# A change to a kernel

A Trainium2 kernel in raw Bass. Each change is traced through the code before it is run; then its result is given, and at the end why.

## The inputs

From the reference program:

~~~python
D_MODEL = 1024
BATCH = 1
SEQ = 128
DEPTH = 2
DEC_BATCH = 1
DEC_SEQ = 512
PAST_LEN = 128
GRID_W = 64
HEAD_DIM = 64
A_HEADS = 8
A_KV_HEADS = 2
WINDOW = 128
ATTN_BLOCK = 128
B_HEADS = 4
CONV_W = 5
GDN_CHUNK = 64
C_HEADS = 4
HGRN_CHUNK = 64
D_A = A_HEADS * HEAD_DIM
D_KV = A_KV_HEADS * HEAD_DIM
D_B = B_HEADS * HEAD_DIM
D_C = C_HEADS * HEAD_DIM
D_MIX = D_A + D_B + D_C
D_IN = (D_A + 2 * D_KV) + (4 * D_B + 4 * B_HEADS) + 5 * D_C
D_FF = 2816
N_EXPERTS = 8
TOP_K = 2
EXPERT_FF = 1024
ROPE_THETA = 10000.0
NORM_EPS = 1e-5
MASK_VALUE = -1e30
TINY = 1e-30
F32 = jnp.float32
kernel_name = 'hybrid_flow_backbone_step'
~~~

The reference program's inputs, by name, type and shape:

~~~text
x_prompt: float32 [1, 128, 1024]
x_sample: float32 [1, 512, 1024]
cache_k: float32 [1, 2, 128, 2, 64]
cache_v: float32 [1, 2, 128, 2, 64]
state_gdn: float32 [1, 2, 2, 4, 64, 64]
state_hgrn: float32 [1, 2, 2, 4, 64, 64]
c: float32 [1, 1024]
c_ctx: float32 [1024]
w_mod: float32 [2, 1024, 6144]
b_mod: float32 [2, 6144]
w_in: float32 [2, 1024, 3088]
conv_w: float32 [2, 5, 768]
attn_sink: float32 [2, 8]
gdn_a_log: float32 [2, 2, 4]
gdn_dt_bias: float32 [2, 2, 4]
gdn_norm_w: float32 [2, 64]
hgrn_lb: float32 [2, 2, 256]
hgrn_norm_w: float32 [2, 64]
w_out: float32 [2, 1024, 1024]
ln_g: float32 [2, 2, 1024]
ln_b: float32 [2, 2, 1024]
ffn_w1: float32 [1, 1024, 2816]
ffn_w3: float32 [1, 1024, 2816]
ffn_w2: float32 [1, 2816, 1024]
moe_router: float32 [1, 1024, 8]
moe_router_b: float32 [1, 8]
moe_w1: float32 [1, 8, 1024, 1024]
moe_w3: float32 [1, 8, 1024, 1024]
moe_w2: float32 [1, 8, 1024, 1024]
~~~

## The kernel

This version passes the check below. Parts that the changes do not touch are left out, as marked.

~~~python
from contextlib import ExitStack
import numpy as np
import concourse.bass as bass
from concourse import mybir
ALU = mybir.AluOpType
ACT = mybir.ActivationFunctionType
F32 = mybir.dt.float32
F16 = mybir.dt.float16
AX_X = mybir.AxisListType.X
P = 128
D = 1024
KT = D // P
LAT = 512
CTX = 128
NT = LAT + CTX
TT = NT // P
DEPTH = 2
HD = 64
# ... lines 19 to 22 left out
CONV = 5
PADW = NT + 6
CVW = NT + 2
SLAB = 256
LEV = 7
NEAR = [0, 1, 2, 3, 4, 7]
UNITS = 20
SLOTS = 4
# ... lines 31 to 39 left out
          ("mk", 2 * 8 * P), ("rev", 2 * P), ("am", 5 * P), ("tie", 64), ("mean", 1), ("tile", 17), ("cos", LAT), ("sin", LAT),
          ("zero", D), ("near", 2 * 6 * 32)]
CONST_AT = {}
_at = 0
for _n, _w in _WIDTH:
    CONST_AT[_n] = (_at, _w)
    _at += _w
NCONST = _at
# ... lines 48 to 72 left out
    mk = np.zeros((P, 8, P))
# ... lines 74 to 83 left out
    mk = np.stack([mk, mk[::-1, :, ::-1]], 1)[:, :, NEAR].reshape(4, 32, 2, 6, 4, 32)
# ... lines 85 to 87 left out
    before = np.where(b >= a, 0.0, -1e30)
    after = np.where(b <= a, 0.0, -1e30)
# ... lines 90 to 94 left out
def chunk(d, n):
    return 4 if n == 4 else (n if d == 0 else 3 - n)
def cv_col(c):
    return c * P + (2 if c == 4 else 0)
# ... lines 99 to 108 left out
def psum_plan():
# ... lines 110 to 113 left out
    for l in range(DEPTH):
# ... lines 115 to 119 left out
        for x in range(len(units)):
# ... lines 121 to 126 left out
                j.append("O" + units[x - 1])
            if l == 0 and x % 2:
# ... lines 129 to 139 stand in the diff
            j += [f"0:E{u + 1}"] if u + 1 < UNITS else []
            j += [f"1:hk{n + 1}"] if x == 1 and n < 4 else []
# ... lines 142 to 155 left out
    plan, turns, base, turn = {}, [0] * SLOTS, {}, 0
    for n, name in enumerate(names):
        for l, at in loops.items():
            if n == at:
                base[l] = list(turns)
        slot = turn % SLOTS
# ... lines 162 to 189 left out
        for l, at in loops.items():
# ... lines 191 to 207 left out
def backbone_kernel(nc, x_prompt, x_sample, cache_k, cache_v, state_gdn, state_hgrn, c, c_ctx, w_mod, b_mod, w_in,
# ... lines 209 to 211 left out
    PS, PS_BASE = psum_plan()
    WP, WP_BASE, WNAMES, SPLIT, SPLIT_BASE = weight_plan()
# ... lines 214 to 220 left out
    with ctx:
# ... lines 222 to 227 left out
        def over(name, shape, at, dt=F32):
            return nc.alloc_sbuf_tensor_at(name, shape, dt, offset=at)
        ADDR = {}
# ... lines 231 to 235 left out
        arena = sb("arena", [P, KT * NT + 5 * NT])
        extra = sb("extra", [P, 2560])
        PADN, CVN = 6 * PADW, 6 * CVW
        mix = sb("mix", [P, PADN + CVN + 6 * NT + TT * 768])
        wbuf = sb("wbuf", [P, 3, 2048])
        va = sb("va", [P, TT, P])
        cachek = sb("cachek", [P, P])
# ... lines 243 to 247 left out
        SG = sb("SG", [P, 4, P])
# ... lines 249 to 278 left out
        yb = [over("yb0", [P, D], ADDR["modrow"]), over("yb1", [P, D], SPARE)]
        sgate = over("sgate", [P, 2, 256], SPARE + 4096)
        aT = over("aT", [P, 3, 512], ADDR["va"], F16)
# ... lines 282 to 287 stand in the diff
        yg = over("yg", [P, 2, TT, D], ADDR["arena"] + 49152)
        slot_i = over("slot_i", [P, 2, 8], ADDR["gates"] + 512, mybir.dt.int32)
# ... lines 290 to 292 left out
        def mem(t, at, *shape):
            v = t[:, at:at + int(np.prod(shape))]
            if len(shape) == 2:
                return v.rearrange("p (a b) -> p a b", a=shape[0])
            if len(shape) == 3:
                return v.rearrange("p (a b c) -> p a b c", a=shape[0], b=shape[1])
            return v
# ... lines 300 to 306 left out
        ident, blk, rot, am, tie = (cst(n) for n in ("ident", "blk", "rot", "am", "tie"))
# ... lines 308 to 312 left out
        hg, mk, rev = cst("hg", 2, 8), cst("mk", 2, 8), cst("rev", 2)
        inc = hg[:, :, 7]
# ... lines 315 to 325 stand in the diff
        lfd = mem(mix, PADN + CVN + 6 * NT, TT * 512)
        iv = mem(mix, PADN + CVN + 6 * NT + TT * 512, TT, 256)
# ... lines 328 to 333 left out
        counts, tiles, firsts, ends, slotf, tilef = (mem(rts, 936 + 12 * i, n) for i, n in
# ... lines 335 to 348 left out
        lf2 = mem(arena, 0, TT * 512)
        sqb = mem(arena, 0, 4, CVW)
# ... lines 351 to 361 stand in the diff
        AH = [mem(arena, 6656, 8, P), mem(mix, 0, 8, P)]
        QB = [mem(arena, 7680, 4, P), mem(mix, 1024, 4, P)]
        KK = [mem(extra, 0, 2, 256), mem(mix, 1536, 2, 256)]
        KTt = [mem(extra, 512, 4, P), mem(mix, 2048, 4, P)]
        KD = [mem(extra, 1024, 2, 256), mem(mix, 2560, 2, 256)]
# ... lines 367 to 373 stand in the diff
        lbrow = mem(extra, 0, 2, 512)
        rows = mem(extra, 1024, 3, P)
        LA, BETA, ZA, SP, BG, EGL, GC, EGC = (gates[:, i] for i in range(8))
        w_full = [sem(f"w_full{i}") for i in range(3)]
        ps_full = [sem(f"ps_full{i}") for i in range(SLOTS)]
        ps_free = [sem(f"ps_free{i}") for i in range(SLOTS)]
        sg = {n: sem(n) for n in (
            "act_chain dve_chain pool_chain "
            "tab_in x_in rope_in cache_in state_in out_done yt_out rows_clear s_clear w_hi w_lo wr_hi wr_ready "
            "w_scaled mod_ready x_ready hi_ready oa_hi oa_lo om_hi om_lo a_hi a_lo "
            "siluc_ready lb_in lb_exp h_ready pad_zero conv_done conv_silu rope_ready sm_in sm_exp prob_ready "
# ... lines 385 to 391 stand in the diff
        st_full = [sem(f"st_full{i}") for i in range(3 * MQ)]
        xg_in = [sem(f"xg_in{i}") for i in range(2)]
# ... lines 394 to 407 left out
        class Lane:
            def __init__(self, eng, chain):
                self.eng, self.chain, self.made, self.took = eng, chain, {}, {}
            def do(self, ins, to=None):
                s = to or self.chain
                self.made[s] = self.made.get(s, 0) + 1
                ins.then_inc(sg[s], 1)
                self.eng.wait_ge(sg[s], self.made[s])
            def need(self, s, n=1):
                self.took[s] = self.took.get(s, 0) + n
                self.eng.wait_ge(sg[s], self.took[s])
            def full(self, job):
                slot, turn = PS[job]
                self.eng.wait_ge(ps_full[slot], turn + 1)
                return ps[:, slot]
            def free(self, ins, job):
                slot, turn = PS[job]
                ins.then_inc(ps_free[slot], 1)
                self.eng.wait_ge(ps_free[slot], turn + 1)
            def done(self, job):
                slot, turn = PS[job]
                self.eng.wait_ge(ps_free[slot], turn + 1)
        def wpiece(slot, n=256):
# ... lines 431 to 439 left out
        def split_parts(what):
            region, n, _ = split_of(what)
            return parts(region[:, 0:KT * n], KT, n)
        def heads_of(state, f):
# ... lines 444 to 453 stand in the diff
            return P - 1 if d == 0 else 0
        xo = [(x_sample, t * P) for t in range(4)] + [(x_prompt, 0)]
# ... lines 456 to 465 left out
        def _(sp):
            sp.dma_start(const[:, :], table[:, 0:NRES]).then_inc(sg["tab_in"], 16)
            for t in range(TT):
                src, r = xo[t]
                sp.dma_start(xin[:, t, :], src[0, r:r + P, :]).then_inc(sg["x_in"], 16)
            last = [None] * 3
            def freed(slot):
# ... lines 473 to 475 left out
                if what == "ffn":
                    sp.wait_ge(sg["w_lo"], SPLIT_BASE[l] + 3 * (SLABS[l] - 1) + slot + 1)
                elif what.startswith("mod"):
                    bank, turn = PS[f"{l}.mp{what[3:]}"]
                    sp.wait_ge(ps_full[bank], turn + 1)
                else:
                    sp.wait_ge(sg["w_lo"], SPLIT[f"{l}.{what}"] + 1)
            def fetch(name):
                slot, turn = WP[name]
# ... lines 485 to 487 left out
                dst = wpiece(slot)
# ... lines 489 to 496 left out
                elif what.startswith("wo"):
                    src = w_out[l][:, int(what[2]) * 256:int(what[2]) * 256 + 256]
# ... lines 499 to 508 left out
                for o, i in parts:
                    sp.dma_start(o, i).then_inc(w_full[slot], 64 // len(parts))
            def slab(l, w1, w3, w2, i):
                for slot, src, dst in ((0, w1, wpiece(0)), (1, w3, wpiece(1)),
                                       (2, w2, wbuf[:, 2, :].rearrange("p (t n) -> p t n", t=2))):
                    sp.wait_ge(sg["w_lo"], i * 3 + (SPLIT_BASE[l] + slot - 2))
                    sp.dma_start(dst, src).then_inc(w_full[slot], 64)
            for l in range(DEPTH):
                lo = 0 if l == 0 else WNAMES.index("1.qa0")
                for name in WNAMES[lo:WNAMES.index(f"{l}.wo3") + 1]:
                    if name == "0.wo0":
# ... lines 520 to 525 stand in the diff
                            sp.wait_ge(sg["out_done"], OUTS * l)
                        else:
                            sp.wait_ge(sg["s_clear"], 1)
                        for S, st in ((SG, state_gdn), (SH, state_hgrn)):
                            for f in range(2):
                                sp.dma_start(diag(S, f), heads_of(st[0, l], f)).then_inc(sg["state_in"], 16)
# ... lines 532 to 545 left out
            def stage(e, s, p, fresh=None):
                sp.dma_start(staged(s, p), expert(e, s, p), cond=fresh).then_inc(st_full[3 * (s % MQ) + p], 16)
            slot, turn = PS["1.wo7"]
            sp.wait_ge(ps_full[slot], turn + 1)
# ... lines 550 to 552 left out
            sp.wait_ge(sg["tiles_ready"], 1)
            owner, fresh = {}, {}
            for s in range(MS):
                if s + 4 < MS:
# ... lines 557 to 560 left out
                    for p in range(2):
                        sp.wait_ge(sg["m_lo13"], 2 * s + p + 1)
                        stage(bass.ds(owner[j], 1), s + 4, p, fresh[j])
                if 4 <= s + 1 < MS:
                    sp.wait_ge(sg["m_lo2"], s - 2)
# ... lines 566 to 571 left out
            for t in range(TT):
                sp.dma_start(xr[:, t, :], x1_rows[t * P:(t + 1) * P, :]).then_inc(sg["xr_in"], 16)
            for t in range(TT):
                sp.wait_ge(sg["lnb_ready"], t + 1)
                dst, r = yo[t]
                sp.dma_start(dst[0, r:r + P, :], yg[:, 0, t, :]).then_inc(sg["yt_out"], 16)
            sp.wait_ge(sg["yt_out"], 16 * TT)
            sp.wait_ge(sg["out_done"], OUTS * DEPTH)
        @block.gpsimd
        def _(pool):
# ... lines 582 to 588 left out
            def lower(l, what):
                L.need("w_hi")
                _, n, _ = split_of(what)
                L.do(g.tensor_tensor(split_parts(what)[1], wpiece(WP[f"{l}.{what}"][0], n), split_parts(what)[0],
                                     ALU.subtract), "w_lo")
            for l in range(DEPTH):
# ... lines 595 to 599 left out
                pool.dma_start(mem(arena, 4096, 2 * LAT), table[:, NRES:NRES + 2 * LAT]).then_inc(sg["rope_in"], 16)
                pool.dma_start(cachek[:, :], cache_k[0, l].rearrange("t g d -> t (g d)")).then_inc(sg["cache_in"], 16)
# ... lines 602 to 610 left out
                L.need("conv_silu")
                L.need("lf_ready")
# ... lines 613 to 644 stand in the diff
                    for d in range(2):
                        L.do(g.tensor_tensor(lp[n % 2][1][:, d], lf[:, chunk(d, n), d * 256:(d + 1) * 256],
# ... lines 647 to 674 left out
                for S, dst in ((SG, new_sg), (SH, new_sh)):
                    for f in range(2):
                        pool.dma_start(heads_of(dst[0, l], f), diag(S, f)).then_inc(sg["out_done"], 16)
# ... lines 678 to 709 left out
            def rows_of(j):
                pool.dma_start(xg[:, j % 2, :], xs_rows[j * P:(j + 1) * P, :]).then_inc(xg_in[j % 2], 16)
# ... lines 712 to 738 left out
        def _(act):
            L = Lane(act, "act_chain")
            a = nc.scalar
            def copy(dst, src, job=None, scale=1.0):
                ins = a.activation(dst, src, ACT.Copy, scale=scale)
                L.free(ins, job) if job else L.do(ins)
# ... lines 745 to 793 left out
            for l in range(DEPTH):
# ... lines 795 to 881 left out
                for t in range(TT):
                    s = L.full(J(f"kv{t}"))
                    copy(ktok[:, t, :], s[:, 0:256])
                    copy(vtok[:, t, :], s[:, 256:512], J(f"kv{t}"))
# ... lines 886 to 907 stand in the diff
                    for d in range(2):
                        L.do(a.activation(lp[n % 2][0][:, d], lf[:, chunk(d, n), d * 256:(d + 1) * 256], ACT.Copy),
# ... lines 910 to 1108 left out
        def _(dve):
            L = Lane(dve, "dve_chain")
            v_ = nc.vector
            def tt(o, x, y, op, to=None, job=None):
                ins = v_.tensor_tensor(o, x, y, op)
                L.free(ins, job) if job else L.do(ins, to)
            def ts(o, x, s1, op0, s2=None, op1=ALU.bypass, to=None, job=None):
                ins = v_.tensor_scalar(o, x, s1, s2, op0, op1)
                L.free(ins, job) if job else L.do(ins, to)
            def stt(o, x, s, y, op0, op1, to=None, job=None):
                ins = v_.scalar_tensor_tensor(out=o, in0=x, scalar=s, in1=y, op0=op0, op1=op1)
                L.free(ins, job) if job else L.do(ins, to)
# ... lines 1121 to 1165 left out
            for l in range(DEPTH):
# ... lines 1167 to 1258 left out
                def update(S, slot, weight, job, n, tile):
                    for d in range(2):
                        cc = chunk(d, n) * P
                        tt(hT[:, tile:tile + 2, cc:cc + P], hT[:, tile:tile + 2, cc:cc + P],
                           slot[:, d * 256:d * 256 + 256].rearrange("p (r i) -> p r i", r=2), ALU.add)
                    if n == 3:
                        L.free(v_.memset(S[:, :, :], 0.0), job)
                        return
                    for f in range(2):
                        r0, r1 = f * HD, (f + 1) * HD
                        for x in range(4):
                            stt(S[r0:r1, x, r0:r1], S[r0:r1, x, r0:r1], weight(f, x)[r0:r1],
# ... lines 1271 to 1302 stand in the diff
                def weigh_q(u):
                    n, x = divmod(u, 4)
                    d, r = divmod(x, 2)
                    cc = chunk(d, n) * P
# ... lines 1307 to 1315 left out
                def collect(n):
# ... lines 1317 to 1323 left out
                    tt(A[:, 0:3], A[:, 0:3], A[:, 3:6], ALU.add)
                    tt(A[:, 0], A[:, 0], A[:, 1], ALU.add)
# ... lines 1326 to 1332 stand in the diff
                for u in range(UNITS):
                    n, x = divmod(u, 4)
# ... lines 1335 to 1358 left out
                for t in range(4):
                    L.need("r_ready")
                    at = 2 * P + (t // 2) * 2 + l
# ... lines 1362 to 1472 left out
        def _(pe):
            L = Lane(pe, None)
            mm_, tr_ = nc.tensor.matmul, nc.tensor.transpose
            def open_(job):
                slot, turn = PS[job]
                if turn:
                    pe.wait_ge(ps_free[slot], turn)
                return ps[:, slot]
            def close(ins, job):
                ins.then_inc(ps_full[PS[job][0]], 1)
# ... lines 1483 to 1486 left out
            def mm(o, w, x, first=True, last=True):
                return mm_(o, w, x, start=first, stop=last, skip_group_check=True)
            def wide(s, w, x, first, last):
                mm(s[:, 0:LAT], w, x[:, 0:LAT], first, last)
                return mm(s[:, LAT:NT], w, x[:, LAT:NT], first, last)
# ... lines 1492 to 1535 left out
            for l in range(DEPTH):
# ... lines 1537 to 1629 left out
                for t in range(TT):
                    s = open_(J(f"kv{t}"))
                    cc = cv_col(t)
# ... lines 1633 to 1640 left out
                close(ins, J("gate"))
                if l == 0:
# ... lines 1643 to 1725 stand in the diff
                    if (l, n) == (0, 0):
                        L.need("hg_ready")
# ... lines 1728 to 1960 left out
    for i, shape in enumerate(_OUTS):
# ... lines 1962 to 1965 left out
~~~

## The check

Each version is built for the chip and then run in the instruction-level simulator with its race detector on. The run must end, and the outputs must be finite and agree with the reference within bounds. A version can fail by a data race, a semaphore race, a deadlock, NaN or inf, wrong values, a read of memory that it has not written, or a refusal by the build. The simulator fills memory that was never written with NaN and refuses most reads of bytes that still belong to an earlier tile.

## Change 1, to the kernel above

~~~diff
--- before.py
+++ after.py
@@ -129,11 +129,13 @@
                 j.append("*mt" + str(x // 2))
         j.append("O" + units[-1])
         j += [f"l2{t}" for t in range(4)] + [f"kv{t}" for t in range(TT)] + ["gate"]
-        for n in range(5):
-            j += [f"grow{n}", f"brow{n}", f"G{n}", f"KQ{n}"]
-            for v in range(LEV):
-                j += [f"W{n}_{v}"] + ([f"T{n}__{v}"] if 0 < v < LEV - 1 else []) + ([f"TT{n}_{v}"] if v else [])
-            j += [f"uw{n}", f"vn{n}", f"gs{n}"]
+        j += ["1:grow0", "1:rf0", "2:G0", "2:KQ0"]
+        for n in range(6):
+            a, c, s = n + 1 < 5, n < 5, n > 0
+            j += [f"0:c{n}"] * c + [f"1:grow{n + 1}"] * a + [f"0:w{n}_1"] * c + [f"3:vn{n - 1}"] * s
+            j += [f"0:t{n}_1"] * c + [f"1:rf{n + 1}"] * a + [f"0:w{n}_2"] * c + [f"3:gs{n - 1}"] * s
+            j += [f"0:t{n}_2"] * c + [f"2:G{n + 1}"] * a + [f"0:w{n}_3", f"0:t{n}_3"] * c + [f"2:KQ{n + 1}"] * a
+            j += [f"0:{x}{n}_{v}" for v in (4, 5, 6) for x in "wt"] * c + [f"3:uw{n}"] * c
         j += ["1:hk0", "0:E0"]
         for u in range(UNITS):
             n, x = divmod(u, 4)
@@ -282,6 +284,7 @@
         aval = over("aval", [P, 2, 256], ADDR["va"] + 3072)
         a16 = over("a16", [P, 2, 2, 256], ADDR["lbt"], F16)
         id16 = over("id16", [P, P], ADDR["revb"], F16)
+        nearb = over("nearb", [P, 384], ADDR["cachek"])
         rts = over("rts", [P, 1024], ADDR["SG"])
         rowg = over("rowg", [P, 5, D], ADDR["arena"])
         xr = over("xr", [P, TT, D], ADDR["arena"] + 24576)
@@ -315,11 +318,7 @@
         pad = mem(mix, 0, 6, PADW)
         ktok = mem(mix, 0, TT, 256)
         vtok = mem(mix, TT * 256, TT, 256)
-        kd = mem(mix, 2 * TT * 256, 8, HD)
-        qg = mem(mix, 2 * TT * 256 + 512, 4, P)
         cv = mem(mix, PADN, 6, CVW)
-        u_b = mem(mix, PADN + 4 * CVW, 8, HD)
-        wT_b = mem(mix, PADN + 4 * CVW + 512, 4, P)
         gbc = mem(mix, PADN + CVN, 4, NT)
         qc = mem(mix, PADN + CVN + 4 * NT, 2, NT)
         lf = mem(mix, PADN + CVN + 6 * NT, TT, 512)
@@ -351,11 +350,21 @@
         rsb = [mem(arena, 4 * CVW + CVW * i, CVW) for i in range(2)]
         osq = mem(arena, 0, 4, NT)
         orb = [mem(arena, 4 * NT, NT), mem(extra, 0, NT)]
-        EG, DM, LT, T_, Tt, Wb, AT = [mem(arena, 1024 * i, 8, P) for i in range(7)]
-        vb = mem(arena, 7168, 8, HD)
-        kbg = mem(arena, 7680, 8, HD)
-        CS = [mem(extra, 1024 * i, 8, P) for i in range(2)]
-        vnew = mem(extra, 2048, 8, HD)
+        LT = [mem(arena, 1024 * i, 8, P) for i in range(2)]
+        AT = [mem(arena, 2048 + 1024 * i, 8, P) for i in range(2)]
+        DM, KQ = mem(arena, 4096, 8, P), mem(arena, 5120, 8, P)
+        CS = mem(arena, 6144, 5, 8 * 32)
+        LTc = mem(arena, 7424, 2, 4, 32)
+        Wc, W5 = mem(arena, 7680, 8, 32), mem(arena, 7936, 4, 32)
+        TT2 = mem(extra, 0, 2, 8, 32)
+        T64, W6 = mem(extra, 512, 8, 64), mem(extra, 1024, 4, 64)
+        vnew, kb = mem(extra, 1536, 8, HD), mem(extra, 2048, 4, P)
+        wflat = wbuf[:, :, :].rearrange("p a b -> p (a b)")
+        qg = [mem(wflat, 512 * i, 4, P) for i in range(2)]
+        kd, vb, kbg, u_b = ([mem(wflat, 1024 * j + 512 * i, 8, HD) for i in range(2)] for j in range(1, 5))
+        wT_b = [mem(wflat, 5120 + 512 * i, 4, P) for i in range(2)]
+        EGf = mem(mix, 2 * TT * 256, 4, P)
+        ebg = [mem(mix, 2 * TT * 256 + 512 + 4 * i, 4) for i in range(2)]
         Eb = [mem(arena, 1024 * i, 8, P) for i in range(3)]
         QE = [mem(arena, 3072 + 896 * i, 7, P) for i in range(2)]
         KE = [mem(arena, 4864 + 896 * i, 7, P) for i in range(2)]
@@ -367,7 +376,7 @@
         RV = mem(extra, 1536, 2, 256)
         lp = [parts(mem(extra, 2048, 512), 2, 256), parts(mem(mix, 3072, 512), 2, 256)]
         AC = [mem(mix, 3584 + 1536 * i, 6, 8, 32) for i in range(2)]
-        near = mem(mix, 6656, 2, 6, 32)
+        near = mem(nearb, 0, 2, 6, 32)
         ebl = [mem(mix, 7040 + 4 * i, 4) for i in range(3)]
         hg16 = modrow[:, :].bitcast(F16).rearrange("p (d v i) -> p d v i", d=2, v=8)
         rev16 = revb[:, :].bitcast(F16).rearrange("p (d i) -> p d i", d=2)
@@ -385,7 +394,7 @@
             "f_in f_ln lf_ready l2_sq l2_r l2_ready ab_in ab_exp la_ready g_ready "
             "eg_ready dm_in dm_exp vk_ready cs_ready t_ready "
             "hg_ready lp_hi lp_lo kk_exp kk_ready kd_ready qe_ready ke_ready ah_ready o_zero o_sq r_ready o_ready "
-            "near_in ah_clear z_ready sq_ready rstd_ready xn_ready v_in v_exp "
+            "near_in lt_ready ltc_ready cs0_ready at_ready t64_clear t64_ready tt_ready t5_act t6_act ah_clear z_ready sq_ready rstd_ready xn_ready v_in v_exp "
             "g2_out zero_in id_ready x1_first x1_out picked_ready slots_ready tiles_ready gates_ready xs_out "
             "m_hi13 m_lo13 m_hi2 m_lo2 m_xt m_xhi m_xlo m_up m_silu m_act m_ahi m_alo m_turn m_at "
             "m_down m_yact m_ydve row_in xr_in yg_in mix_ready lnv_ready lnr_ready lnx_ready lng_ready lnb_ready").split()}
@@ -444,10 +453,10 @@
             return state.rearrange("d (r f) k v -> f k (d r) v", f=2)[f]
         def diag(S, f):
             return S[f * HD:(f + 1) * HD, :, f * HD:(f + 1) * HD]
-        def per_half(v, f):
-            return v[:, 4 * f:4 * f + 4].rearrange("p (d r) i -> p d r i", d=2)
         def per_dir(v, d):
-            return v.rearrange("p (f e r) i -> p f e r i", f=2, e=2)[:, :, d]
+            return v[:, 4 * d:4 * d + 4].rearrange("p (f r) i -> p f r i", f=2)
+        def early(d, p):
+            return (64 * p, 64 * p + 32) if d == 0 else (64 * p + 32, 64 * p)
         def gate_of(v, d, c):
             return v[:, d, 4 * c:4 * c + 4].rearrange("p (r f) -> p f r", r=2)
         def last_row(d):
@@ -520,6 +529,9 @@
                         blank = table[:, CONST_AT["zero"][0]:CONST_AT["zero"][0] + D]
                         for j in range(MT):
                             sp.dma_start(xs_rows[j * P:(j + 1) * P, :], blank).then_inc(sg["zero_in"], 16)
+                    if name == f"{l}.wo0":
+                        slot, turn = PS[f"{l}.gs4"]
+                        sp.wait_ge(ps_full[slot], turn + 1)
                     fetch(name)
                     if name == f"{l}.kv":
                         if l:
@@ -613,32 +625,44 @@
                 L.do(g.tensor_tensor(sqb, cv[:, 0:4, :], cv[:, 0:4, :], ALU.mult), "l2_sq")
                 L.need("g_ready")
                 L.done(f"{l}.kv4")
-                for n in range(5):
-                    if n:
-                        L.done(f"{l}.gs{n - 1}")
+                L.do(g.memset(T64, 0.0), "t64_clear")
+                def scaled(n):
+                    if n >= 2:
+                        L.full(f"{l}.uw{n - 2}")
+                        L.full(f"{l}.gs{n - 2}")
                     for d in range(2):
                         cc = chunk(d, n)
                         for dst, src, sc in ((vb, vtok, BETA), (kbg, ktok, BG), (kd, ktok, EGL)):
-                            L.do(g.tensor_tensor(per_dir(dst, d), src[:, cc].rearrange("p (r f j) -> p f r j", r=2, f=2),
+                            L.do(g.tensor_tensor(per_dir(dst[n % 2], d),
+                                                 src[:, cc].rearrange("p (r f j) -> p f r j", r=2, f=2),
                                                  gate_of(sc, d, cc).unsqueeze(3).broadcast_to([P, 2, 2, HD]), ALU.mult))
                     L.need("eg_ready")
-                    for f in range(2):
-                        r0, r1 = f * HD, (f + 1) * HD
-                        for d in range(2):
-                            cc = cv_col(chunk(d, n))
-                            L.do(g.tensor_tensor(qg[r0:r1, 2 * d:2 * d + 2, :], cv[r0:r1, 0:2, cc:cc + P],
-                                                 EG[r0:r1, f * 4 + 2 * d:f * 4 + 2 * d + 2, :], ALU.mult),
-                                 "vk_ready" if f and d else None)
-                    L.done(f"{l}.G{n}")
-                    for v in range(LEV):
-                        if v == 2:
-                            L.need("t_ready")
-                        if v > 2:
-                            L.done(f"{l}.TT{n}_{v - 2}")
-                        for f in range(2):
-                            L.do(g.tensor_tensor(per_half(CS[v % 2], f), per_half(LT, f),
-                                                 mk[:, :, v].unsqueeze(2).broadcast_to([P, 2, 2, P]), ALU.mult),
-                                 "cs_ready" if f else None)
+                    for d in range(2):
+                        cc = cv_col(chunk(d, n))
+                        L.do(g.tensor_copy(ebg[n % 2][:, 2 * d:2 * d + 2], EGf[:, 2 * d:2 * d + 2, last_row(d)]))
+                        L.do(g.tensor_tensor(qg[n % 2][:, 2 * d:2 * d + 2, :], cv[:, 0:2, cc:cc + P],
+                                             EGf[:, 2 * d:2 * d + 2, :], ALU.mult), "vk_ready" if d else None)
+                def attend(n):
+                    L.done(f"{l}.KQ{n}")
+                    if n >= 2:
+                        L.full(f"{l}.gs{n - 2}")
+                    L.do(g.tensor_tensor(AT[n % 2], DM, KQ, ALU.mult), "at_ready")
+                scaled(0)
+                attend(0)
+                for n in range(5):
+                    L.need("ltc_ready")
+                    if n:
+                        L.full(f"{l}.w{n - 1}_4")
+                    for v in range(1, 5):
+                        L.do(g.tensor_tensor(CS[:, v].rearrange("p (d m i) -> p d m i", d=2, m=4), LTc,
+                                             near[:, :, v].unsqueeze(2).broadcast_to([P, 2, 4, 32]), ALU.mult), "cs_ready")
+                    if n < 4:
+                        scaled(n + 1)
+                        attend(n + 1)
+                    L.done(f"{l}.t{n}_4")
+                    for b in range(4):
+                        r = slice(32 * b, 32 * b + 32)
+                        L.do(g.tensor_copy(LT[n % 2][r, :, r], TT2[r, 1]), "tt_ready" if b == 3 else None)
                 L.done(f"{l}.gs4")
                 def lower_gates(n):
                     L.need("lp_hi")
@@ -886,22 +910,69 @@
                 s = L.full(J("gate"))[:, 0:80].rearrange("p (d k n) -> p d k n", d=2, k=2)
                 L.do(a.activation(EGC, s[:, :, 0], ACT.Exp))
                 L.do(a.activation(EGL, s[:, :, 1], ACT.Exp), "v_exp")
-                for n in range(5):
-                    if n:
-                        L.done(J(f"gs{n - 1}"))
-                    s = L.full(J(f"grow{n}"))
-                    L.do(a.activation(EG, s.rearrange("p (m i) -> p m i", m=8), ACT.Exp), "eg_ready")
+                act.dma_start(near.rearrange("p d v i -> p (d v i)"),
+                              table[:, CONST_AT["near"][0]:NCONST]).then_inc(sg["near_in"], 16)
+                def decay(n):
                     L.need("dm_in")
                     L.do(a.activation(DM, DM, ACT.Exp), "dm_exp")
-                    for v in range(1, LEV):
-                        j = J(f"W{n}_{v}")
-                        copy(Wb, L.full(j).rearrange("p (m i) -> p m i", m=8), j)
+                def rows_of(n):
+                    j = J(f"rf{n}")
+                    if n:
+                        act.wait_ge(sg["vk_ready"], 5 * l + n)
+                    L.do(a.activation(EGf, L.full(j)[:, 0:512].rearrange("p (m i) -> p m i", m=4), ACT.Exp), "eg_ready")
+                def products(n):
+                    j = J(f"KQ{n}")
+                    if n:
+                        act.wait_ge(sg["at_ready"], 5 * l + n)
+                    copy(KQ.rearrange("p (d f r) i -> p f d (r i)", d=2, f=2),
+                         L.full(j).rearrange("p (f d i) -> p f d i", f=2, d=2), j)
+                def negate(dst, j, m):
+                    s = L.full(j)[:, 0:m * dst.shape[2]].rearrange("p (m i) -> p m i", m=m)
+                    L.free(a.activation(dst, s, ACT.Copy, scale=-1.0), j)
+                rows_of(0)
+                decay(0)
+                products(0)
+                for n in range(5):
+                    L.need("lt_ready")
+                    if n:
+                        act.wait_ge(sg["cs_ready"], 4 * (5 * l + n))
+                    for b in range(4):
+                        r = slice(32 * b, 32 * b + 32)
+                        L.do(a.activation(LTc.rearrange("p d m i -> p (d m) i")[r], LT[n % 2][r, :, r], ACT.Copy),
+                             "ltc_ready" if b == 3 else None)
+                    if n < 4:
+                        decay(n + 1)
+                    negate(Wc, J(f"w{n}_1"), 8)
+                    if n < 4:
+                        rows_of(n + 1)
+                    negate(Wc, J(f"w{n}_2"), 8)
+                    negate(Wc, J(f"w{n}_3"), 8)
+                    if n < 4:
+                        products(n + 1)
+                    negate(Wc, J(f"w{n}_4"), 8)
+                    L.done(J(f"t{n}_4"))
+                    if n == 0:
+                        L.need("t64_clear")
+                    for d in range(2):
+                        for b in range(2):
+                            r = slice(64 * d + 32 * b, 64 * d + 32 * b + 32)
+                            L.do(a.activation(T64[r, 4 * d:4 * d + 4, 32 * b:32 * b + 32], TT2[r, 0, 4 * d:4 * d + 4], ACT.Copy),
+                                 "t64_ready" if (d, b) == (1, 1) else None)
+                    negate(W5, J(f"w{n}_5"), 4)
+                    s = L.full(J(f"t{n}_5")).rearrange("p (m i) -> p m i", i=32)
+                    for p in range(2):
+                        e, z = early(1, p)
+                        L.do(a.activation(LT[n % 2][e:e + 32, 4:8, z:z + 32], s[e:e + 32, 0:4], ACT.Copy))
+                    L.do(a.activation(T64[64:96, 4:8, 32:64], s[64:96, 16:20], ACT.Copy), "t5_act")
+                    negate(W6, J(f"w{n}_6"), 4)
+                    s = L.full(J(f"t{n}_6"))[:, 0:256].rearrange("p (m i) -> p m i", m=4)
+                    L.do(a.activation(LT[n % 2][64:128, 4:8, 0:64], s[64:128], ACT.Copy), "t6_act")
                     s = L.full(J(f"uw{n}"))
-                    copy(u_b, s[:, 0:512].rearrange("p (m i) -> p m i", m=8))
-                    copy(wT_b, s[:, 512:1024].rearrange("p (m i) -> p m i", m=4), J(f"uw{n}"))
+                    if n >= 2:
+                        L.done(J(f"vn{n - 2}"))
+                    copy(u_b[n % 2], s[:, 0:512].rearrange("p (m i) -> p m i", m=8))
+                    copy(wT_b[n % 2], s[:, 512:1024].rearrange("p (m i) -> p m i", m=4), J(f"uw{n}"))
                 L.done(J("gs4"))
-                act.dma_start(near.rearrange("p d v i -> p (d v i)"),
-                              table[:, CONST_AT["near"][0]:NCONST]).then_inc(sg["near_in"], 16)
                 def upper_gates(n):
                     if n >= 2:
                         act.wait_ge(sg["kd_ready"], 5 * l + n - 1)
@@ -1271,32 +1342,88 @@
                                 slot[r0:r1, 512 + x * HD:512 + (x + 1) * HD], ALU.mult, ALU.add,
                                 job=job if (f, x) == (1, 3) else None)
                 L.need("o_zero")
-                for n in range(5):
-                    s = L.full(J(f"grow{n}")).rearrange("p (m i) -> p m i", m=8)
-                    L.need("eg_ready")
+                wide = lambda j: L.full(J(j)).rearrange("p (m i) -> p m i", m=8)
+                both = lambda v: v.rearrange("p (d m) i -> p d m i", d=2)
+                near_of = lambda v: near[:, :, v].unsqueeze(2).broadcast_to([P, 2, 4, 32])
+                def differences(n):
+                    s = wide(f"grow{n}")
+                    if n:
+                        dve.wait_ge(sg["at_ready"], 5 * l + n)
                     for d in range(2):
                         gg = gate_of(GC, d, chunk(d, n)).unsqueeze(3).broadcast_to([P, 2, 2, P])
                         tt(per_dir(DM, d), per_dir(s, d), gg, ALU.subtract, job=J(f"grow{n}") if d else None)
-                    ts(DM, DM, 0.0, ALU.min, to="dm_in")
+                    for d in range(2):
+                        w = am[:, (1 + 2 * d) * P:(2 + 2 * d) * P].unsqueeze(1).broadcast_to([P, 4, P])
+                        stt(DM[:, 4 * d:4 * d + 4], DM[:, 4 * d:4 * d + 4], 0.0, w, ALU.min, ALU.add, to="dm_in" if d else None)
+                def beta_keys(n):
+                    s = L.full(J(f"rf{n}"))[:, 512:1024].rearrange("p (m i) -> p m i", m=4)
+                    dve.wait_ge(sg["eg_ready"], 5 * l + n + 1)
+                    for d in range(2):
+                        cc = cv_col(chunk(d, n))
+                        tt(kb[:, 2 * d:2 * d + 2], cv[:, 2:4, cc:cc + P], s[:, 2 * d:2 * d + 2], ALU.mult,
+                           job=J(f"rf{n}") if d else None)
+                def system(n):
                     L.need("dm_exp")
-                    for f in range(2):
-                        tt(per_half(DM, f), per_half(DM, f), inc.unsqueeze(2).broadcast_to([P, 2, 2, P]), ALU.mult)
-                    eight = lambda j: L.full(J(j)).rearrange("p (m i) -> p m i", m=8)
-                    tt(LT, DM, eight(f"brow{n}"), ALU.mult, job=J(f"brow{n}"))
-                    tt(LT, LT, eight(f"G{n}"), ALU.mult, job=J(f"G{n}"))
-                    tt(AT, DM, eight(f"KQ{n}"), ALU.mult, job=J(f"KQ{n}"))
-                    idb = ident.unsqueeze(1).broadcast_to([P, 8, P])
-                    tt(T_, idb, eight(f"W{n}_0"), ALU.subtract, job=J(f"W{n}_0"))
-                    tt(Tt, idb, CS[0], ALU.subtract, to="t_ready")
-                    for v in range(1, LEV):
-                        if v < LEV - 1:
-                            tt(T_, T_, eight(f"T{n}__{v}"), ALU.subtract, job=J(f"T{n}__{v}"))
-                        tt(Tt, Tt, eight(f"TT{n}_{v}"), ALU.subtract, job=J(f"TT{n}_{v}"))
-                    L.done(J(f"uw{n}"))
-                    s = L.full(J(f"vn{n}"))
-                    tt(vnew, u_b, s[:, 0:512].rearrange("p (m i) -> p m i", m=8), ALU.subtract, job=J(f"vn{n}"))
-                    update(SG, L.full(J(f"gs{n}")), lambda f, x: EG[:, f * 4 + x, last_row(x // 2):last_row(x // 2) + 1],
-                           J(f"gs{n}"), n, 4)
+                    if n >= 2:
+                        L.full(J(f"uw{n - 2}"))
+                    s = L.full(J(f"G{n}")).rearrange("p (f d r i) -> p d f r i", f=2, d=2, r=2)
+                    for d in range(2):
+                        ins = v_.tensor_tensor(per_dir(LT[n % 2], d), per_dir(DM, d), s[:, d], ALU.mult)
+                        if d == 0:
+                            L.do(ins)
+                    ins.then_inc(sg["lt_ready"], 1)
+                    dve.wait_ge(sg["lt_ready"], 5 * l + n + 1)
+                def add(n, v):
+                    j = J(f"t{n}_{v}")
+                    flat = TT2.rearrange("p a m i -> p (a m i)")
+                    tt(flat, flat, L.full(j)[:, 0:512], ALU.add, job=j)
+                dve.wait_ge(sg["near_in"], 16 * (l + 1))
+                differences(0)
+                beta_keys(0)
+                system(0)
+                for n in range(6):
+                    if n < 5:
+                        L.need("ltc_ready")
+                        tt(CS[:, 0].rearrange("p (d m i) -> p d m i", d=2, m=4), LTc, near_of(0), ALU.mult, to="cs0_ready")
+                    if n < 4:
+                        differences(n + 1)
+                    if n < 5:
+                        j = J(f"c{n}")
+                        if n:
+                            L.full(J(f"t{n - 1}_5"))
+                            dve.wait_ge(sg["tt_ready"], 5 * l + n)
+                            dve.wait_ge(sg["t64_ready"], 5 * l + n)
+                        s = L.full(j)[:, 0:256].rearrange("p (m i) -> p m i", m=8)
+                        tt(both(TT2[:, 0]), near_of(5), both(s), ALU.subtract, job=j)
+                        tt(both(TT2[:, 1]), near_of(5), CS[:, 0].rearrange("p (d m i) -> p d m i", d=2, m=4), ALU.subtract,
+                           to="t_ready")
+                    if n:
+                        j = J(f"vn{n - 1}")
+                        tt(vnew, u_b[(n - 1) % 2], L.full(j)[:, 0:512].rearrange("p (m i) -> p m i", m=8), ALU.subtract, job=j)
+                    if n < 5:
+                        add(n, 1)
+                    if n < 4:
+                        beta_keys(n + 1)
+                    if n < 5:
+                        add(n, 2)
+                    if n:
+                        j = J(f"gs{n - 1}")
+                        update(SG, L.full(j), lambda f, y: ebg[(n - 1) % 2][:, y:y + 1], j, n - 1, 4)
+                    if n < 4:
+                        system(n + 1)
+                    if n == 5:
+                        break
+                    add(n, 3)
+                    add(n, 4)
+                    j = J(f"t{n}_5")
+                    s = L.full(j).rearrange("p (m i) -> p m i", i=32)
+                    for p in range(2):
+                        e, z = early(0, p)
+                        L.do(v_.tensor_copy(LT[n % 2][e:e + 32, 0:4, z:z + 32], s[e:e + 32, 0:4]))
+                    L.free(v_.tensor_copy(T64[32:64, 0:4, 0:32], s[32:64, 16:20]), j)
+                    j = J(f"t{n}_6")
+                    s = L.full(j)[:, 0:256].rearrange("p (m i) -> p m i", m=4)
+                    L.free(v_.tensor_copy(LT[n % 2][0:64, 0:4, 64:128], s[0:64]), j)
                 def keys(n):
                     L.need("kk_exp")
                     ts(KK[n % 2], KK[n % 2], -1.0, ALU.mult, 1.0, ALU.add, to="kk_ready")
@@ -1326,7 +1453,6 @@
                     for b in range(4):
                         r = slice(32 * b, 32 * b + 32)
                         tt(AH[n % 2][r, :, r], A[r, 0], A[r, 2], ALU.add, to="ah_ready" if b == 3 else None)
-                dve.wait_ge(sg["near_in"], 16 * (l + 1))
                 L.need("ah_clear")
                 keys(0)
                 weigh_q(0)
@@ -1643,83 +1769,169 @@
                     pe.wait_ge(sg["state_in"], 64)
                 else:
                     pe.wait_ge(sg["state_in"], 128)
-                problems = [(f, d, r) for f in range(2) for d in range(2) for r in range(2)]
+                problems = [(d, f, r) for d in range(2) for f in range(2) for r in range(2)]
+                paired = [(d, f, r) for r in range(2) for d, f in ((0, 0), (1, 1), (0, 1), (1, 0))]
                 L.done(J("gate"))
-                for n in range(5):
-                    def gate_row(v, d, r, f):
-                        at = 4 * chunk(d, n) + 2 * r + f
-                        return v[:, d, at:at + 1].broadcast_to([P, P])
-                    def at(m):
-                        return slice(m * P, (m + 1) * P)
+                def at(m, w=P):
+                    return slice(m * w, (m + 1) * w)
+                def grow(n):
                     s = open_(J(f"grow{n}"))
-                    for m, (f, d, r) in enumerate(problems):
-                        ins = mm(s[:, at(m)], gate_row(LA, d, r, f), inc[:, d])
+                    for m, (d, f, r) in enumerate(problems):
+                        c = 4 * chunk(d, n) + 2 * r + f
+                        ins = mm(s[:, at(m)], LA[:, d, c:c + 1].broadcast_to([P, P]), inc[:, d])
                     close(ins, J(f"grow{n}"))
-                    s = open_(J(f"brow{n}"))
-                    for m, (f, d, r) in enumerate(problems):
-                        ins = mm(s[:, at(m)], gate_row(BETA, d, r, f), ident)
-                    close(ins, J(f"brow{n}"))
-                    for job, first_tile in ((J(f"G{n}"), 2), (J(f"KQ{n}"), 0)):
-                        s = open_(job)
-                        for m, (f, d, r) in enumerate(problems):
-                            cc = cv_col(chunk(d, n))
-                            r0, r1 = f * HD, (f + 1) * HD
-                            ins = mm(s[:, at(m)], cv[r0:r1, 2 + r, cc:cc + P], cv[r0:r1, first_tile + r, cc:cc + P])
-                        close(ins, job)
-                    L.need("cs_ready")
-                    s = open_(J(f"W{n}_0"))
+                def row_factors(n):
+                    s = open_(J(f"rf{n}"))
+                    for i, (v, w) in enumerate(((LA, None), (BETA, ident))):
+                        for x in range(4):
+                            d, r = divmod(x, 2)
+                            for f in range(2):
+                                c = 4 * chunk(d, n) + 2 * r + f
+                                ins = mm(s[f * HD:(f + 1) * HD, i * 512 + x * P:i * 512 + (x + 1) * P],
+                                         v[:, d, c:c + 1].broadcast_to([P, HD]), inc[:, d] if w is None else w)
+                    close(ins, J(f"rf{n}"))
+                def gram(n, job):
+                    if job == "G":
+                        L.done(J(f"rf{n}"))
+                    s = open_(J(f"{job}{n}"))
+                    for d, f, r in paired:
+                        cc = cv_col(chunk(d, n))
+                        h = slice(f * HD, (f + 1) * HD)
+                        ins = mm(s[:, at(4 * f + 2 * d + r)], cv[h, 2 + r, cc:cc + P],
+                                 kb[h, 2 * d + r] if job == "G" else cv[h, r, cc:cc + P])
+                    close(ins, J(f"{job}{n}"))
+                def tiles(s, at_, lhs, rhs):
                     for m in range(8):
-                        ins = mm(s[:, at(m)], CS[0][:, m], ident)
-                    close(ins, J(f"W{n}_0"))
-                    for v in range(1, LEV):
-                        L.need("cs_ready")
-                        if v == 1:
-                            L.need("t_ready")
-                        else:
-                            L.done(J(f"TT{n}_{v - 1}"))
-                        s = open_(J(f"W{n}_{v}"))
-                        for m in range(8):
-                            ins = mm(s[:, at(m)], CS[v % 2][:, m], T_[:, m])
-                        close(ins, J(f"W{n}_{v}"))
-                        L.done(J(f"W{n}_{v}"))
-                        if v < LEV - 1:
-                            s = open_(J(f"T{n}__{v}"))
-                            for m in range(8):
-                                ins = mm(s[:, at(m)], Tt[:, m], Wb[:, m])
-                            close(ins, J(f"T{n}__{v}"))
-                        s = open_(J(f"TT{n}_{v}"))
-                        for m in range(8):
-                            ins = mm(s[:, at(m)], Wb[:, m], Tt[:, m])
-                        close(ins, J(f"TT{n}_{v}"))
-                    L.need("vk_ready")
-                    L.done(J(f"TT{n}_{LEV - 1}"))
-                    s = open_(J(f"uw{n}"))
-                    for m, (f, d, r) in enumerate(problems):
-                        mm(s[:, m * HD:(m + 1) * HD], Tt[:, m], vb[:, m])
-                        x = 2 * d + r
-                        ins = mm(s[f * HD:(f + 1) * HD, 512 + x * P:512 + (x + 1) * P], kbg[:, m], Tt[:, m])
-                    close(ins, J(f"uw{n}"))
+                        for b in range(4):
+                            r = slice(32 * b, 32 * b + 32)
+                            ins = mm(s[r, at_ + 32 * m:at_ + 32 * m + 32], lhs[r, 32 * m:32 * m + 32], rhs(r, m))
+                    return ins
+                def new_values(n):
+                    if n < 0:
+                        return
                     L.done(J(f"uw{n}"))
-                    s = open_(J(f"vn{n}"))
                     if n:
                         L.done(J(f"gs{n - 1}"))
-                    for x in range(4):
-                        for f in range(2):
-                            m = f * 4 + x
-                            ins = mm(s[:, m * HD:(m + 1) * HD], wT_b[:, x], SG[:, x, f * HD:(f + 1) * HD])
+                    s = open_(J(f"vn{n}"))
+                    for m, (d, f, r) in enumerate(problems):
+                        x = 2 * d + r
+                        ins = mm(s[:, at(m, HD)], wT_b[n % 2][:, x], SG[:, x, f * HD:(f + 1) * HD])
                     close(ins, J(f"vn{n}"))
+                def outputs(n):
+                    if n < 0:
+                        return
                     L.done(J(f"vn{n}"))
-                    L.done(J(f"KQ{n}"))
+                    pe.wait_ge(sg["at_ready"], 5 * l + n + 1)
                     s = open_(J(f"gs{n}"))
                     for x in range(4):
-                        mm(s[:, at(x)], SG[:, x], qg[:, x], True, False)
+                        d, r = divmod(x, 2)
+                        mm(s[:, at(x)], SG[:, x], qg[n % 2][:, x], True, False)
                         for f in range(2):
-                            mm(s[f * HD:(f + 1) * HD, at(x)], vnew[:, f * 4 + x], AT[:, f * 4 + x], False, True)
+                            m = 4 * d + 2 * f + r
+                            mm(s[f * HD:(f + 1) * HD, at(x)], vnew[:, m], AT[n % 2][:, m], False, True)
                     for x in range(4):
+                        d, r = divmod(x, 2)
                         for f in range(2):
-                            ins = mm(s[f * HD:(f + 1) * HD, 512 + x * HD:512 + (x + 1) * HD], kd[:, f * 4 + x],
-                                     vnew[:, f * 4 + x])
+                            m = 4 * d + 2 * f + r
+                            ins = mm(s[f * HD:(f + 1) * HD, 512 + x * HD:512 + (x + 1) * HD], kd[n % 2][:, m], vnew[:, m])
                     close(ins, J(f"gs{n}"))
+                flat = lambda v: v.rearrange("p m i -> p (m i)")
+                def widen(n, v):
+                    j = J(f"w{n}_{v}")
+                    L.need("cs_ready")
+                    if v == 1:
+                        L.need("t_ready")
+                    else:
+                        L.done(J(f"t{n}_{v - 1}"))
+                    close(tiles(open_(j), 0, CS[:, v], lambda r, m: TT2[r, 0, m]), j)
+                def turned(n, v):
+                    j = J(f"t{n}_{v}")
+                    L.done(J(f"w{n}_{v}"))
+                    s = open_(j)
+                    tiles(s, 0, flat(TT2[:, 1]), lambda r, m: Wc[r, m])
+                    close(tiles(s, 256, flat(Wc), lambda r, m: TT2[r, 1, m]), j)
+                grow(0)
+                row_factors(0)
+                gram(0, "G")
+                gram(0, "KQ")
+                for n in range(6):
+                    more = n < 4
+                    if n == 5:
+                        new_values(4)
+                        outputs(4)
+                        break
+                    Tt = LT[n % 2]
+                    L.need("cs0_ready")
+                    close(tiles(open_(J(f"c{n}")), 0, CS[:, 0], lambda r, m: ident[r, r]), J(f"c{n}"))
+                    if more:
+                        grow(n + 1)
+                    widen(n, 1)
+                    new_values(n - 1)
+                    turned(n, 1)
+                    if more:
+                        row_factors(n + 1)
+                    widen(n, 2)
+                    outputs(n - 1)
+                    turned(n, 2)
+                    if more:
+                        gram(n + 1, "G")
+                    widen(n, 3)
+                    turned(n, 3)
+                    if more:
+                        gram(n + 1, "KQ")
+                    widen(n, 4)
+                    turned(n, 4)
+                    j = J(f"w{n}_5")
+                    L.done(J(f"t{n}_4"))
+                    s = open_(j)
+                    for m in range(4):
+                        for p in range(2):
+                            for d in range(2):
+                                e, z = early(d, p)
+                                ins = mm(s[z:z + 32, 32 * m:32 * m + 32], Tt[e:e + 32, 4 * d + m, z:z + 32],
+                                         TT2[e:e + 32, 0, 4 * d + m])
+                    close(ins, j)
+                    L.done(j)
+                    j = J(f"t{n}_5")
+                    s = open_(j)
+                    for m in range(4):
+                        for p in range(2):
+                            for d in range(2):
+                                e, z = early(d, p)
+                                ins = mm(s[e:e + 32, 32 * m:32 * m + 32], W5[z:z + 32, m], TT2[z:z + 32, 1, 4 * d + m])
+                    for m in range(4):
+                        for d in range(2):
+                            e, z = early(d, d)
+                            ins = mm(s[z:z + 32, 512 + 32 * m:544 + 32 * m], TT2[z:z + 32, 1, 4 * d + m], W5[z:z + 32, m])
+                    close(ins, j)
+                    L.done(j)
+                    L.need("t5_act")
+                    L.need("t64_ready")
+                    L.need("tt_ready")
+                    j = J(f"w{n}_6")
+                    s = open_(j)
+                    for m in range(4):
+                        for d in range(2):
+                            e, z = (0, 64) if d == 0 else (64, 0)
+                            ins = mm(s[z:z + 64, 64 * m:64 * m + 64], Tt[e:e + 64, 4 * d + m, z:z + 64], T64[e:e + 64, 4 * d + m])
+                    close(ins, j)
+                    L.done(j)
+                    j = J(f"t{n}_6")
+                    s = open_(j)
+                    for m in range(4):
+                        for d in range(2):
+                            e, z = (0, 64) if d == 0 else (64, 0)
+                            ins = mm(s[e:e + 64, 64 * m:64 * m + 64], W6[z:z + 64, m], Tt[z:z + 64, 4 * d + m, z:z + 64])
+                    close(ins, j)
+                    L.need("vk_ready")
+                    L.done(j)
+                    L.need("t6_act")
+                    s = open_(J(f"uw{n}"))
+                    for m, (d, f, r) in enumerate(problems):
+                        mm(s[:, at(m, HD)], Tt[:, m], vb[n % 2][:, m])
+                        x = 2 * d + r
+                        ins = mm(s[f * HD:(f + 1) * HD, 512 + x * P:512 + (x + 1) * P], kbg[n % 2][:, m], Tt[:, m])
+                    close(ins, J(f"uw{n}"))
                 def keys(n):
                     L.need("kk_ready")
                     L.need("lp_lo")
~~~

### Trace

1. Hunks in order.
- Plan: per-chunk jobs pinned to slots: 0 for c/w/t, 1 for grow/rf, 2 for G/KQ, 3 for uw/vn/gs.
- `nearb`: 384 floats laid at `cachek`.
- Names: `LT`, `AT` doubled in arena; `DM`, `KQ`, `CS`, `LTc`, `Wc`, `W5` in arena; `TT2`, `T64`, `W6`, `vnew`, `kb` in extra; `qg`, `kd`, `vb`, `kbg`, `u_b`, `wT_b` doubled in `wbuf`; `EGf`, doubled `ebg` in mix.
- New semaphores; `per_dir` and `early`.
- sp: `wo0` waits for `gs4`.
- Pool: `scaled`, `attend`, CS levels, diagonal copies.
- ACT: near load moved up, `decay`, `rows_of`, `products`, `negate`.
- DVE: `differences`, `beta_keys`, `system`, `add`, staggered `update`.
- PE: 32-row and 64-row tiles, and one-chunk lookahead.

2. Extents. Arena holds 13*640 = 8320 floats. LT 0-2048, AT 2048-4096, DM to 5120, KQ to 6144, CS (5*256) to 7424, LTc to 7680, Wc to 7936, W5 to 8064. Extra holds 2560: TT2 0-512, T64 512-1024, W6 1024-1280, vnew 1536-2048, kb 2048-2560. `wflat` holds 6144: qg 0-1024, the four pairs to 5120, wT_b 5120-6144. Everything ends inside its tensor. EGf takes mix 2560-3072 and ebg 3072-3080, clear of ktok and vtok (0-2560) and of cv at PADN = 3876.

3. Do weights land on live operands? `sp.wait_ge(ps_full[slot], turn + 1)` for `gs4` stands before `wo0`. The uw4 and vn4 matmuls precede gs4 on PE, and DVE reads u_b before vn4 is freed, which PE awaits in `outputs`. At the front, Pool waits `L.done(kv4)`. The exact weight list between kv and wo0 is left out.

4. Is near read before it arrives? DVE waits `near_in >= 16*(l+1)` before its first `system`. Pool reads near after `ltc_ready`, which ACT raises after `lt_ready`, which DVE raises after that wait. Ordered. What follows cachek under the longer nearb is left out.

5. PSUM tiles. `tiles` maps row tile r to output quadrant r, so different row tiles hit different quadrants. `w_5` maps e to z, which are distinct quadrants for all four (d, p). `gram` puts f=0 in bank 0 and f=1 in bank 1. At t_5, ACT reads bank 0 quadrants 1 and 3 and bank 1 quadrant 2, while DVE reads bank 0 quadrants 0 and 2 and bank 1 quadrant 1. The Trainium skill's PSUM page allows different quadrants of one bank at once. At t_6 the halves 0:64 and 64:128 separate them. DVE alone frees t_5, but PE also needs `t5_act`, and later `t6_act`.

6. Values. DM becomes exp(min(diff,0)+mask), so the wrong triangle of LT and AT is zero. G multiplies k_a by beta_b*k_b through `kb`. LT is filled with inverse blocks: diagonal by Pool, 32-blocks at t_5, 64-blocks at t_6. T64's untouched quarter is zero from `g.memset(T64, 0.0)`, awaited through `t64_clear`. No discrepancy shows.

7. Single buffers. DM is rewritten in `differences(n)` after `at_ready >= 5l+n`, so attend(n-1) has finished. KQ likewise. EGf is rewritten after `vk_ready >= 5l+n`. LTc is rewritten after `cs_ready >= 4(5l+n)` and `lt_ready`, which DVE raises after its own LTc read. TT2 is restarted after full t_5, `tt_ready` and `t64_ready`. LT[(n+1)%2] is rewritten after full uw{n-1}. AT waits for full gs{n-2}; its reader is PE, so that suffices.

8. Double buffers written in `scaled(n)`: vb, kbg, kd, qg and ebg, behind `L.full(uw{n-2})` and `L.full(gs{n-2})`. For vb, kbg, kd and qg the readers are matmuls up to gs{n-2}, so `full` covers them. Who reads ebg? `update(SG, L.full(j), lambda f, y: ebg[(n - 1) % 2][:, y:y + 1], j, n - 1, 4)` on DVE, and only after gs is full. `full` tells of PE's end, not of DVE's read. Does another wait cover it?

9. First meeting, l=0. Pool trip n=1 calls `scaled(2)`: full uw0, full gs0, six multiplies, `need("eg_ready")` for the third count, then `g.tensor_copy(ebg[0][:, 2d:2d+2], ...)`. DVE trip n=1 waits for full gs0, does two hT additions, then eight `stt` instructions whose scalar is ebg[0]. Both are released by the same event.

10. Does the third `eg_ready` imply update(0)? ACT `rows_of(2)` needs vk_ready >= 2 (scaled 0 and 1) and full rf2. PE issues rf2 after turned(1,1), before outputs(0); its slot 1 was freed by grow2, read in `differences(2)` at the top of DVE trip 1, before update(0). ACT's earlier `dm_in` and `w1_1` depend on DVE's differences(2) and t_ready, also before update(0). Pool's `ltc_ready` for n=1 comes from system(1), in DVE's trip n=0. w0_4 and uw0 come before update(0) too. Nothing Pool has waited for follows update(0).

11. The reverse order, Pool write before DVE read, is not enforced either: DVE's last waits before update(0) are vn0, t1_1, rf2 with eg_ready, t1_2 and gs0, and none comes after Pool's ebg copy. `vk_ready` is read only by ACT and PE, later in the chunk. The accesses are unordered both ways. If Pool won, the state would decay by chunk 2's factor.

12. Middle trip: scaled(3) writes ebg[1] against update(1), same pattern. Last: scaled(4) writes ebg[0] against update(2), same. update(3) takes the `n == 3` memset and reads no ebg. The old code waited `L.done(gs{n-1})` on Pool and ACT; those waits, which included DVE's read, were removed here.

13. Other removed waits: u_b and wT_b are covered by `L.done(vn{n-2})`; SG by `L.done(gs{n-1})` in new_values; vnew by DVE's vn step, which needs PE's vn after gs{n-2}. Slot order in the plan agrees with PE issue order (c, grow, w1, vn, t1, rf, w2, gs, t2, G, w3, t3, KQ, w4...w6, t6, uw). No deadlock shows.

14. Weighing: the one fault found is ebg, present on every schedule as an unordered Pool write against a DVE read, first at chunk 0 against scaled(2) in layer 0. Any wrong numbers would follow from it. The forecast is a data race report.

Verdict before the run: it fails with a data race (chance of passing: 6 in 100).

### Result

The version deadlocked.

~~~text
DeadlockException: Deadlock detected!
simulate(): machine quiescent with 40 timeline(s) still parked — deadlock:
  core 0 I-14630: parked on SemWait { wait: SyncWait { sync_type: semaphore, id: 109, ant_name: Some("ps_free2"), wait_mode: sem_ge_imm, wait_value: Some(43), wait_reg: None }, receive_overhead_ns: 29 }
  core 0 I-2297: parked on SemWait { wait: SyncWait { sync_type: semaphore, id: 109, ant_name: Some("ps_free2"), wait_mode: sem_ge_imm, wait_value: Some(44), wait_reg: None }, receive_overhead_ns: 35 }
  core 0 I-264: parked on SemWait { wait: SyncWait { sync_type: semaphore, id: 106, ant_name: Some("ps_full3"), wait_mode: sem_ge_imm, wait_value: Some(57), wait_reg: None }, receive_overhead_ns: 0 }
[cut]
~~~

## Trying a fix

The message parks one timeline on `ps_free2` at 43, one on `ps_free2` at 44 and one on `ps_full3` at 57; its list is cut. `open_` waits for the turn itself, `done` for turn plus one. So 43 fits PE opening `KQ0`, 44 Pool's `L.done` of `KQ0` in `attend(0)`, and 57 SP awaiting `gs4`: likely turns 42 for `G0`, 43 for `KQ0`. The old `LT` product carried `job=J(f"G{n}")`. The new `system` only has `ins.then_inc(sg["lt_ready"], 1)`, so no engine frees any `G`, and `KQ0` cannot open. The second product must free `G{n}`. ACT, the only engine besides DVE that waits on `lt_ready`, can wait for that free instead, so one increment serves. The other printed new jobs have a free. Pool's wait before rewriting `ebg`, found in steps 8 to 11, likewise lacks the reader's free and becomes `done`.

~~~diff
--- before.py
+++ after.py
@@ -630,5 +630,5 @@
                     if n >= 2:
                         L.full(f"{l}.uw{n - 2}")
-                        L.full(f"{l}.gs{n - 2}")
+                        L.done(f"{l}.gs{n - 2}")
                     for d in range(2):
                         cc = chunk(d, n)
@@ -934,5 +934,5 @@
                 products(0)
                 for n in range(5):
-                    L.need("lt_ready")
+                    L.done(J(f"G{n}"))
                     if n:
                         act.wait_ge(sg["cs_ready"], 4 * (5 * l + n))
@@ -1372,6 +1372,5 @@
                         if d == 0:
                             L.do(ins)
-                    ins.then_inc(sg["lt_ready"], 1)
-                    dve.wait_ge(sg["lt_ready"], 5 * l + n + 1)
+                    L.free(ins, J(f"G{n}"))
                 def add(n, v):
                     j = J(f"t{n}_{v}")
~~~

Each `G` now gets its one free after both reads, so `KQ` opens, and ACT still reads `LT` only after DVE wrote it. Later frees of slot 2 follow through PE's `open_`. Pool's stronger wait makes no cycle: DVE needs nothing from `scaled(n)` to reach `update` of chunk n-2. The space totals stay. The risk is a fault the deadlock hid, chiefly in left-out lines around `wbuf` and `cachek`. Chance of passing: 77 in 100.

The patched version passed the check.

The pass bears out that the missing free of `G` was the deadlock, since the other hunk only strengthens a wait and cannot end one. Nothing else that the deadlock hid fails the check in the patched version; the version was not run on a chip. It cures that fault. The `ebg` hunk was not tested alone. It also holds the `vb`, `kbg`, `kd` and `qg` writes behind `update`, an overlap given up; waiting just before the `ebg` copy would do. `lt_ready` stays declared but unused.

## Why change 1 failed

The rule comes from the code: a turn of a slot opens only when the turn before it is freed, and only an increment of the slot's `ps_free` supplies that, for these jobs from the instruction given to `L.free`. Before the change the last read of `G{n}` carried the free. The Trainium skill's page on debugging hangs lists unsatisfiable waits as a cause, so a chip would hang too (not run).

The trace in hindsight. Step 13 went wrong: "No deadlock shows" was drawn from the slot order agreeing with PE's issue order. Order is only half of the slot protocol. The other half is that each job has exactly one release. Listing them for slot 2 would have shown KQ freed by `copy(..., j)` in `products`, and G with `L.full` in `system` but only `lt_ready` after it. `grow`, `rf`, `c` and `vn` all pass `job=`. Step 7 even relied on `lt_ready` without asking what that increment replaced.

The race of steps 8 to 12 is a sound reading of the failing text, but no run shows it: the first one stops before KQ0, long before chunk 2, and the patched version no longer has it. Step 14 therefore forecast a fault that the program never reaches. In the patched version `L.done(f"{l}.gs{n - 2}")` waits for the release that `update` attaches to its last state instruction.

To carry over. When a change rewrites a consumer of PSUM slots with turn counters, list for every job the one instruction that increments its `ps_free`, especially where an instruction's increment goes to a new semaphore. Matching issue order alone does not rule out a deadlock.
